# A change to a kernel

A Trainium2 kernel in raw Bass. Each change is traced through the code before it is run; then its result is given, and at the end why.

## The inputs

From the reference program:

~~~python
D_MODEL = 1024
BATCH = 1
SEQ = 512
DEPTH = 2
DEC_BATCH = 8
DEC_SEQ = 1
PAST_LEN = 4096
PAGE_SIZE = 128
N_MIXERS = 2
N_A_LAYERS = (DEPTH + 1) // 2
N_B_LAYERS = DEPTH // 2
D_CONV = D_MODEL
CONV_A_W = 3
D_RNN = D_MODEL
N_RG_BLOCKS = 8
RG_BLOCK = D_RNN // N_RG_BLOCKS
CONV_B_W = 4
RG_C = 8.0
N_GROUPS = 4
EXP_PER_GROUP = 8
N_EXPERTS = N_GROUPS * EXP_PER_GROUP
TOP_K = 2
D_EXPERT = 512
MOE_BLOCK = 128
ALPHA = (2.0 * DEPTH) ** 0.25
BETA = (8.0 * DEPTH) ** -0.25
LN_EPS = 1e-5
kernel_name = "hybrid_shortconv_rglru_hmoe_step"
~~~

The reference program's inputs, by name, type and shape:

~~~text
x_prompt: float32 [1, 512, 1024]
x_sample: float32 [8, 1, 1024]
state_conv_a: float32 [1, 8, 2, 1024]
state_conv_b: float32 [1, 8, 3, 1024]
state_h: float32 [1, 8, 1024]
a_w_in: float32 [1, 1024, 3072]
a_conv_w: float32 [1, 3, 1024]
a_w_out: float32 [1, 1024, 1024]
b_w_in: float32 [1, 1024, 2048]
b_conv_w: float32 [1, 4, 1024]
b_conv_b: float32 [1, 1024]
b_gate_a_w: float32 [1, 8, 128, 128]
b_gate_a_b: float32 [1, 1024]
b_gate_x_w: float32 [1, 8, 128, 128]
b_gate_x_b: float32 [1, 1024]
b_lambda: float32 [1, 1024]
b_w_out: float32 [1, 1024, 1024]
ln1_g: float32 [2, 1024]
ln1_b: float32 [2, 1024]
ln2_g: float32 [2, 1024]
ln2_b: float32 [2, 1024]
moe_w_group: float32 [2, 1024, 4]
moe_w_expert: float32 [2, 1024, 32]
moe_w_gate: float32 [2, 32, 1024, 512]
moe_w_up: float32 [2, 32, 1024, 512]
moe_w_down: float32 [2, 32, 512, 1024]
~~~

## The kernel

This version passes the check below. Parts that the changes do not touch are left out, as marked.

~~~python
from contextlib import ExitStack
import concourse.bass as bass
from concourse import mybir
F32 = mybir.dt.float32
BF16 = mybir.dt.bfloat16
I32 = mybir.dt.int32
ALU = mybir.AluOpType
ACT = mybir.ActivationFunctionType
AX = mybir.AxisListType.X
P = 128
D = 1024
KT = D // P
SEQ = 512
DEC = 8
T = SEQ + DEC
TT = 104
NT = T // TT
LAST = SEQ - (NT - 1) * TT
HALF = T // 2
DEPTH = 2
# ... lines 21 to 27 left out
NE = GROUPS * EPG
TOPK = 2
FE = 512
FT = FE // P
FH = FE // 2
ROWS = 64
CAP = 48
# ... lines 35 to 37 left out
RING = 9
SLOT = KT * FE
# ... lines 40 to 53 left out
R_B1 = R_G1 + DEPTH
R_G2 = R_B1 + DEPTH
# ... lines 56 to 58 left out
U_OUT = 2
POS_IN = (0, U_IN[0] + U_OUT + 3 * NE)
POS_OUT = (POS_IN[0] + U_IN[0], POS_IN[1] + U_IN[1])
POS_EXP = (POS_OUT[0] + U_OUT, POS_OUT[1] + U_OUT)
UNROLL = 3
HEAD = UNROLL
FIRST_BANK = (0, 2, 4, 6, 0)
FIRST_ORDER = (0, 2, 1, 3, 4)
WARM = 12
# ... lines 68 to 74 stand in the diff
    if pos == 0:
        return 1
    if pos < U_IN[0]:
        return 3
    return 2 if POS_IN[1] <= pos < POS_OUT[1] else 1
# ... lines 80 to 86 stand in the diff
        def sb(name, shape, dt=F32):
            return ctx.enter_context(nc.sbuf_tensor(name, shape, dt))
        def sem(name):
            return ctx.enter_context(nc.semaphore(name))
        def sems(name, n):
            return [sem(f"{name}{i}") for i in range(n)]
        x1_dram = [nc.dram_tensor(f"x1_{l}", [T, D], F32).ap() for l in range(DEPTH)]
        rows_dram = nc.dram_tensor("yrows", [T, TOPK, D], F32).ap()
        half_rows = rows_dram.rearrange("t k (h n) -> (t k h) n", h=2)
        ring = sb("ring", [P, RING, SLOT])
        A = sb("A", [P, KT * T])
        Bt = sb("Bt", [P, KT * T])
        C = sb("C", [P, 6 * D])
# ... lines 100 to 102 left out
        gb = sb("gb", [P, 2 * DEPTH, KT])
        ident = sb("ident", [P, P])
        conv0 = sb("conv0", [P, DEPTH, KT, DEC])
        spx = sb("spx", [P, 6, KT])
        new_cols = sb("new_cols", [P, KT, 20])
        before = sb("before", [TT, TT], BF16)
        ones = sb("ones", [TT, TT], BF16)
        iota = sb("iota", [TT, max(CAP, NBLK)])
        thr = sb("thr", [TT, MAXQ])
        tokid = sb("tokid", [TT, NT])
        destid = sb("destid", [TT, TOPK, NT])
        rev = sb("rev", [TT, NE])
        ones_f = sb("ones_f", [TT, NE])
        unused = sb("unused", [TT, 2 * DEPTH])
        half_neg = sb("half_neg", [TT, NT])
        wts = sb("wts", [TT, TOPK * NT])
        idx = sb("idx", [CAP, NBLK], I32)
        cur = sb("cur", [CAP, 3], I32)
        over_i = sb("over_i", [1, OVER + 1], I32)
        stat = sb("stat", [TT, 8, NT])
        ps = ctx.enter_context(nc.psum_tensor("ps", [P, 8, 512], F32))
        xT = A[:, :].rearrange("p (k t) -> p k t", k=KT)
        hT = Bt[:, :].rearrange("p (k t) -> p k t", k=KT)
        xtok = C[:TT, 0:NT * D].rearrange("p (i d) -> p i d", i=NT)
        rowt = Bt[:NROW, 0:D]
        tmp = [C[:, i * T:(i + 1) * T] for i in range(9)]
        pad = C[:, 9 * T:10 * T + WB - 1]
        xk = [C[:TT, i * D:(i + 1) * D] for i in range(NT)]
        sq, sq_sum = C[:, T:2 * T], C[:, 0:T]
        wb = C[:, 2 * T:2 * T + KT * NC].rearrange("p (k c) -> p k c", k=KT)
        csum = C[:, 2 * T + KT * NC:2 * T + (KT + 2) * NC].rearrange("p (a c) -> p a c", a=2)
# ... lines 134 to 142 stand in the diff
            for s in shape[1:]:
                n *= s
            v = Bt[:shape[0], rt[0]:rt[0] + n]
# ... lines 146 to 158 left out
        oh = route([TT, TOPK, NT, NE])
        s5 = route([TT, 16, NT])
        ohtok = route([TT, TOPK, NT, NE])
# ... lines 162 to 165 left out
        s10 = route([TT, 12, TOPK * NT])
        cmpq = route([TT, TOPK * NT, MAXQ])
        rowhot = route([TT, TOPK * NT, CAP])
        rowover = route([TT, TOPK * NT, CAP])
        blkhot = route([TT, TOPK * NT, OVER])
# ... lines 171 to 176 stand in the diff
        picked = sb("picked", [TT, NT, NE], BF16)
        dest = Bt[:CAP, rt[0]:rt[0] + 2 * NBLK].bitcast(I32).rearrange("p (h b) -> p h b", h=2)
        assert rt[0] + 2 * NBLK <= 7 * 512, rt[0]
        xg = [A[:ROWS, i * D:(i + 1) * D] for i in range(UNROLL)]
        xgT = A[:, 3 * D:3 * D + KT * ROWS].rearrange("p (k t) -> p k t", k=KT)
        gated = C[:, 5 * D:5 * D + FH]
        hidT = C[:, 5 * D + FH:5 * D + FH + FT * ROWS]
        yo = [A[:, 3 * D + KT * ROWS:4 * D], Bt[:, 7 * 512:8 * 512], C[:, 5 * D + 512:6 * D]]
# ... lines 185 to 197 left out
        L = range(DEPTH)
# ... lines 199 to 223 left out
        lt_act = sem("lt_act")
        norm_ok = sem("norm_ok")
# ... lines 226 to 231 stand in the diff
        xT_dve = sem("xT_dve")
        xT_act = sem("xT_act")
        final_out = sem("final_out")
        g_mul = [sem(f"g_mul{l}") for l in L]
        v_mul = [sem(f"v_mul{l}") for l in L]
        var_ok = sem("var_ok")
        rstd_ok = sem("rstd_ok")
        x_done = sem("x_done")
        x_done2 = sem("x_done2")
# ... lines 241 to 250 left out
        idx_ok = [sem(f"idx_ok{l}") for l in L]
        over_done = [sem(f"over_done{l}") for l in L]
        gath = [sem(f"gath{l}_{j}") for l in L for j in range(UNROLL)]
        t_mm = [sem(f"t_mm{l}") for l in L]
        t_sb = [sem(f"t_sb{l}") for l in L]
# ... lines 256 to 258 left out
        y_mm = [sem(f"y_mm{l}") for l in L]
        y_act = [sem(f"y_act{l}") for l in L]
        h_mm = [sem(f"h_mm{l}") for l in L]
        h_sb = [sem(f"h_sb{l}") for l in L]
        y_out = sems("y_out", UNROLL)
# ... lines 264 to 268 left out
        v_gu = [sem(f"v_gu{l}") for l in L]
        v_silu = [sem(f"v_silu{l}") for l in L]
        v_hid = [sem(f"v_hid{l}") for l in L]
        v_y = [sem(f"v_y{l}") for l in L]
        v_ya = [sem(f"v_ya{l}") for l in L]
# ... lines 274 to 279 stand in the diff
        w_in1 = a["b_w_in"][0].rearrange("(k p) (j m q) -> p k j m q", k=KT, j=2, m=KT // 2)
        w_out = [w[0].rearrange("(k p) n -> p k n", p=P) for w in (a["a_w_out"], a["b_w_out"])]
# ... lines 282 to 291 left out
        def all_rows_out(engine, l):
            for j in range(UNROLL):
# ... lines 294 to 296 left out
        def _(sp):
            def room(pos, off=0):
                if pos >= RING:
                    sp.wait_ge(freed, pos - RING + 1 + off)
            def expert(l, pos, e, off=0):
                for u, w in enumerate((gates, ups, downs)):
                    room(pos + u, off)
                    s = ring_slot(pos + u)
                    out = ring[:, s, :] if u < 2 else ring[:, s, :].rearrange("p (m n) -> p m n", m=FT)
                    sp.dma_start(out, w[l][e]).then_inc(loaded[s], 16)
            def input_unit0(c):
                for j in range(3):
                    out = ring[:, ring_slot(c), :KT * 3 * P].rearrange("p (k j q) -> p k j q", k=KT, j=3)
                    sp.dma_start(out[:, :, j, :], w_in0[:, :, j, c, :]).then_inc(loaded[ring_slot(c)], 16)
            def rows_back(l):
                all_rows_out(sp, l)
                sp.wait_ge(scaled, l + 1)
                for i in range(NT):
                    sp.dma_start(picks[l][i], rows_dram[i * TT:(i + 1) * TT]).then_inc(rows_in_sb[i], 16)
            def first_unit(j):
                out = ring[:, 0, :KT * 3 * P].rearrange("p (k j q) -> p k j q", k=KT, j=3)
                sp.dma_start(out[:, :, j, :], w_in0[:, :, j, 0, :]).then_inc(first_in[2 - j] if j else loaded[0], 16)
            def input_unit1(m):
                pos = POS_IN[1] + m
                room(pos)
                for j in range(2):
                    out = ring[:, ring_slot(pos), :].rearrange("p (k j q) -> p k j q", k=KT, j=2)
                    sp.dma_start(out[:, :, j, :], w_in1[:, :, j, m, :]).then_inc(loaded[ring_slot(pos)], 16)
            def prompt_in(i):
                sp.dma_start(xtok[:, i, :], a["x_prompt"][0, i * TT:(i + 1) * TT, :]).then_inc(x_in[i], 16)
            prompt_in(0)
            prompt_in(1)
            sp.dma_start(xtok[:LAST, NT - 1, :], a["x_prompt"][0, SEQ - LAST:, :]).then_inc(x_in[NT - 1], 16)
# ... lines 330 to 332 left out
            for l in L:
                if l == 0:
# ... lines 335 to 343 stand in the diff
                    for j, w in enumerate((w_ga, w_gx)):
                        out = ring[:, ring_slot(pos), j * D:(j + 1) * D].rearrange("p (n q) -> p n q", n=KT)
                        sp.dma_start(out, w).then_inc(loaded[ring_slot(pos)], 16)
                    router_weights(sp, 1)
                for u in range(U_OUT):
                    pos = POS_OUT[l] + u
                    room(pos)
# ... lines 351 to 376 stand in the diff
            rows_back(1)
        @block.gpsimd
        def _(pool):
            n = [0]
            def step(ins):
                n[0] += 1
                ins.then_inc(pool_c, 1)
                pool.wait_ge(pool_c, n[0])
            step(pool.memset(ident[:, :], 0.0))
            step(pool.memset(before[:, :], 1.0))
            pool.affine_select(out=ident[:, :], in_=ident[:, :], compare_op=ALU.not_equal, fill=1.0,
# ... lines 388 to 393 stand in the diff
            pool.memset(wr[:, :, NC:NC + 1], 1.0).then_inc(consts, 1)
            pool.memset(wr[:, :, NC + 1:], 0.0).then_inc(consts, 1)
            pool.memset(wsq[:, :NC + 1], 0.0).then_inc(consts, 1)
            pool.memset(wsq[:, NC + 1:], 1.0).then_inc(consts, 1)
            pool.iota(iota[:, :], pattern=[[1, max(CAP, NBLK)]], base=0, channel_multiplier=0,
                      allow_small_or_imprecise_dtypes=True).then_inc(consts, 1)
            pool.iota(thr[:, :], pattern=[[CAP, MAXQ]], base=CAP, channel_multiplier=0,
# ... lines 401 to 403 left out
            pool.iota(destid[:, :, :], pattern=[[2, TOPK], [4 * TT, NT]], base=-NODEST, channel_multiplier=4,
# ... lines 405 to 408 left out
            for l in L:
                pool.wait_ge(var_ok, l + 1 + l * NT)
                pool.tensor_tensor(stat[:, 3, :], stat[:, 2, :], half_neg[:, :], ALU.pow).then_inc(rstd_ok, 1)
                pool.wait_ge(x1_out, 16 * NT * (l + 1))
                pool.wait_ge(turned1, NT * (l + 1))
                pool.wait_ge(idx_ok[l], 1)
                def gather(e):
                    if e >= UNROLL:
                        pool.wait_ge(t_mm[l], e - UNROLL + 1)
                    pool.indirect_dma_start(
                        out=xg[e % UNROLL][:CAP], out_offset=None, in_=x1_dram[l],
                        in_offset=bass.IndirectOffsetOnAxis(ap=idx[:, e:e + 1], axis=0),
                        bounds_check=T - 1, oob_is_err=False,
                    ).then_inc(gath[UNROLL * l + e % UNROLL], 16)
                def scatter(rows, where, done):
                    for nh in range(2):
                        pool.indirect_dma_start(
                            out=half_rows, out_offset=bass.IndirectOffsetOnAxis(ap=where(nh), axis=0),
# ... lines 427 to 444 stand in the diff
                    with pool.Fori(0, n_over) as o:
# ... lines 446 to 450 left out
                        pool.indirect_dma_start(
                            out=xg[0][:CAP], out_offset=None, in_=x1_dram[l],
                            in_offset=bass.IndirectOffsetOnAxis(ap=cur[:, 0:1], axis=0),
                            bounds_check=T - 1, oob_is_err=False,
# ... lines 455 to 457 left out
                        scatter(yo[0], lambda nh: cur[:, 1 + nh:2 + nh], v_out[l])
# ... lines 459 to 461 left out
                for i in range(NT):
# ... lines 463 to 471 stand in the diff
                for k in range(KT):
# ... lines 473 to 482 left out
            def turn_tile(x, bank0, q, i):
                xv = x.rearrange("r (k p) -> r k p", k=KT)
                for k in range(KT):
                    mm = pe.transpose(ps[:, bank0 + k // 4, (k % 4) * TT:(k % 4 + 1) * TT], xv[:, k, :],
                                      ident[:TT, :TT])
                return mm
            def warm(n):
                for _ in range(n):
                    pe.matmul(ps[:, 3, :P], ident[:, :], ident[:, :], start=True, stop=True)
            def conv_product(c, j, n, hf, first=False):
                s = ring_slot(c)
                return product(ps[:, 2 * (n % 4) + hf, :HALF],
                               lambda k: ring[:, s, (k * 3 + j) * P:(k * 3 + j + 1) * P],
# ... lines 496 to 546 left out
            for l in L:
# ... lines 548 to 591 left out
                def turn_token(i):
                    if i >= 3:
                        pe.wait_ge(xn_done, 2 * NT * l + i - 2)
# ... lines 595 to 601 left out
                for u in range(U_OUT):
                    pe.wait_ge(loaded[ring_slot(POS_OUT[l] + u)], load_target(POS_OUT[l] + u))
# ... lines 604 to 651 left out
                pe.wait_ge(xn_done, 2 * NT * l + NT)
# ... lines 653 to 656 left out
                def overflow_rows():
                    def sums(at, n_, lhs, rhs):
                        for c in range(TOPK * NT):
                            mm = pe.matmul(ps[:CAP, 5, at:at + n_], lhs[:, c, :], rhs(c),
                                           start=(c == 0), stop=(c == TOPK * NT - 1))
                        return mm
                    pe.wait_ge(hot_ok, 3 * l + 2)
                    sums(64, NE, rowhot, lambda c: ohdest[:, c // NT, c % NT, :]).then_inc(idx_mm, 1)
# ... lines 665 to 667 left out
                def turn_rows(x, done, free=False):
                    xv = x.rearrange("r (p k) -> r k p", k=KT)
                    for k in range(KT):
                        mm = pe.transpose(ps[:, 0, k * ROWS:(k + 1) * ROWS], xv[:, k, :], ident[:ROWS, :ROWS])
                        if free and k == 0:
                            mm.then_inc(freed, 1)
                    mm.then_inc(done, 1)
                def project(u, slot, free, prior=True):
                    for k in range(KT):
                        for hf in range(2):
                            col = k * FE + hf * FH
                            mm = pe.matmul(ps[hf * ROWS:(hf + 1) * ROWS, 1, u * FH:(u + 1) * FH],
                                           xgT[:, k, :], ring[:, slot, col:col + FH],
                                           start=(k == 0), stop=(k == KT - 1))
# ... lines 682 to 687 stand in the diff
                        if free and c == 0:
                            mm.then_inc(freed, 1)
                    mm.then_inc(done, 1)
                def down(slot, done):
                    for m in range(FT):
                        at = (m % 2) * P + (m // 2) * ROWS
                        for nh in range(2):
                            mm = pe.matmul(ps[nh * ROWS:(nh + 1) * ROWS, 2, :], hidT[:, at:at + ROWS],
                                           ring[:, slot, m * D + nh * 512:m * D + (nh + 1) * 512],
                                           start=(m == 0), stop=(m == FT - 1))
                    mm.then_inc(done, 1)
                def expert(e, e0, trip=0, more=True, first=False):
                    pos = POS_EXP[l] + 3 * e0
                    slots = [ring_slot(pos + u) for u in range(3)]
                    pe.wait_ge(t_sb[l], e + 1)
                    pe.wait_ge(loaded[slots[0]], load_target(pos) + trip * 16)
                    project(0, slots[0], True, prior=not first)
                    pe.wait_ge(loaded[slots[1]], load_target(pos + 1) + trip * 16)
                    b = (e0 + 1) % UNROLL
                    if more:
                        pe.wait_ge(gath[UNROLL * l + b], 16 * ((e0 + 1) // UNROLL + 1) + trip * 16)
                    project(1, slots[1], False).then_inc(gu_mm[l], 1)
                    if more:
                        turn_rows(xg[b], t_mm[l], True)
                    if first:
                        overflow_rows()
                    pe.wait_ge(hid_ok[l], e + 1)
                    turn_hidden(h_mm[l], not more)
                    pe.wait_ge(loaded[slots[2]], load_target(pos + 2) + trip * 16)
# ... lines 717 to 736 stand in the diff
                        pe.wait_ge(v_gath[l], o * 16 + 16)
                        pe.matmul(ps[:ROWS, 1, :ROWS], ident[:, :ROWS], ident[:, :ROWS], start=True, stop=True)
# ... lines 739 to 754 stand in the diff
                            pe.wait_ge(xT_act, i - 1)
                        turn_tile(xk[i], 4 + 2 * (i % 2), 1, i).then_inc(turned2, 1)
# ... lines 757 to 763 stand in the diff
            n = [0]
            def step(ins):
                n[0] += 1
                ins.then_inc(act_c, 1)
                act.wait_ge(act_c, n[0])
# ... lines 769 to 780 left out
            rows_in(R_G1, DEPTH, a["ln1_g"])
            rows_in(R_B1, DEPTH, a["ln1_b"])
# ... lines 783 to 804 left out
            for l in L:
# ... lines 806 to 835 left out
                def norm_loads(q):
                    g, b = (a["ln1_g"], a["ln1_b"]) if q % 2 == 0 else (a["ln2_g"], a["ln2_b"])
                    act.dma_start(gain, g[l:l + 1, :].broadcast_to([TT, D])).then_inc(par_in, 16)
                    act.dma_start(shift, b[l:l + 1, :].broadcast_to([TT, D])).then_inc(par_in, 16)
# ... lines 840 to 844 left out
                n_new = (10, 20)[l]
                act.wait_ge(h_done[l], KT)
# ... lines 847 to 852 stand in the diff
                if l == 0:
                    act.dma_start(na_p[0, 0], new_rows[0:2]).then_inc(state_out, 16)
# ... lines 855 to 865 left out
                for i in range(NT):
                    act.wait_ge(turned1, NT * l + i + 1)
                    act.activation(xk[i].rearrange("r (a b) -> r a b", a=2), ps[:TT, 2 * (i % 3):2 * (i % 3) + 2, :],
                                   ACT.Identity, bias=stat[:, 4, i:i + 1], scale=stat[:, 3, i:i + 1]).then_inc(xn_done, 1)
                    act.wait_ge(xn_done, 2 * NT * l + i + 1)
                    act.dma_start(x1_dram[l][i * TT:(i + 1) * TT, :], xk[i]).then_inc(x1_out, 16)
# ... lines 872 to 876 left out
                def expert(e, e0, trip=0):
                    act.wait_ge(gu_mm[l], e + 1)
                    act.wait_ge(hid_ok[l], e)
                    act.activation(gated, ps[:, 1, :FH], ACT.Silu).then_inc(silu_ok[l], 1)
                    act.wait_ge(y_mm[l], e + 1)
                    j = e0 % UNROLL
                    if e0 >= UNROLL:
                        act.wait_ge(y_out[j], rows_target(l, j, e0 // UNROLL) + trip * 32)
                    act.activation(yo[j], ps[:, 2, :], ACT.Copy).then_inc(y_act[l], 1)
# ... lines 886 to 892 stand in the diff
                        norm_loads(2 * l + 1)
                with act.Fori(0, TRIPS) as i:
                    for j in range(UNROLL):
                        expert(i * UNROLL + (HEAD + j), HEAD + j, i)
                for e in TAIL:
                    expert(e, e)
                act.wait_ge(idx_ok[l], 2)
                n_over = act.value_load(over_i[0:1, OVER:OVER + 1], min_val=0, max_val=OVER)
                with act.If(n_over > 0):
                    all_rows_out(act, l)
                    with act.Fori(0, n_over) as o:
                        act.wait_ge(v_gu[l], o + 1)
                        act.activation(gated, ps[:, 1, :FH], ACT.Silu).then_inc(v_silu[l], 1)
                        act.wait_ge(v_y[l], o + 2)
# ... lines 907 to 912 stand in the diff
                                   accum_out=stat[:, 6, i:i + 1]).then_inc(sq2_ok, 1)
                def normal(i):
                    act.wait_ge(norm_ok, l + 1 + l * NT + i + 1)
                    act.activation(xk[i], xk[i], ACT.Identity, bias=stat[:, 4, i:i + 1],
# ... lines 917 to 925 stand in the diff
                    rows = prompt_rows(i)
                    act.wait_ge(x_done2, i + 1)
                    act.dma_start(y_prompt[0, i * TT:i * TT + rows, :], xk[i][:rows]).then_inc(final_out, 16)
                    if rows < TT:
                        act.dma_start(y_sample[:, 0, :], xk[i][rows:]).then_inc(final_out, 16)
                spread(0)
# ... lines 932 to 941 stand in the diff
            act.wait_ge(state_out, 16 * 8)
        @block.vector
        def _(dve):
            n = [0]
            def step(ins):
                n[0] += 1
                ins.then_inc(dve_c, 1)
                dve.wait_ge(dve_c, n[0])
            def tsc(out, x, s1, op, s2=None, op1=None):
                return dve.tensor_scalar(out, x, s1, s2, op, op1) if op1 else dve.tensor_scalar(out, x, s1, None, op)
            tt, stt = dve.tensor_tensor, dve.scalar_tensor_tensor
# ... lines 953 to 961 left out
            step(tsc(spx[:, 3, :], lam, -1.0, ALU.mult))
# ... lines 963 to 975 left out
            tsc(y, y, -RG_C, ALU.mult).then_inc(lam_ok, 1)
            def state_taps(l, r_state, r_w, taps):
                out = conv0[:, l, :, :]
                for w in range(taps):
                    st = feat[:, :, r_state + w:r_state + DEC * taps:taps]
# ... lines 981 to 1011 left out
            def st(r, i):
                return stat[:, r, i:i + 1]
            for l in L:
                if l == 1:
                    R, I, DEC_A, TH, G1 = tmp[2], tmp[3], tmp[4], tmp[5], tmp[8]
                    dve.wait_ge(xn_done, 2 * NT)
                    dve.wait_ge(turned2, NT)
                    dve.memset(pad[:, :WB - 1], 0.0).then_inc(pad_ok, 1)
                    def conv(c):
# ... lines 1021 to 1029 left out
                        stt(x, pad[:, WB - 1:], tap(R_WB + 3, c), G1, ALU.mult, ALU.add).then_inc(xc_done, 1)
                        dve.wait_ge(xc_done, c + 1)
                    def recurrence(c):
# ... lines 1033 to 1043 left out
                        stt(R, R, -1.0, TH, ALU.add, ALU.mult).then_inc(sq_in, 1)
# ... lines 1045 to 1052 left out
                        stt(hT[:, c, :], G1, 0.5, TH, ALU.mult, ALU.mult).then_inc(h_done[1], 1)
# ... lines 1054 to 1065 left out
                for m in range(KT):
                    dve.wait_ge(out_mm, KT * l + m + 1)
                    stt(halves(xT[:, m, :]), halves(xT[:, m, :]), ALPHA, banks(PAIR[m]), ALU.mult, ALU.add).then_inc(zT_done, 1)
                    if m == 0:
                        dve.wait_ge(wr_in, 32 * (l + 1))
                        dve.wait_ge(gb_in, 16 * 2 * DEPTH)
# ... lines 1072 to 1092 left out
                tsc(stat[:, 2, :], stat[:, 2, :], 0.0, ALU.max, LN_EPS, ALU.add).then_inc(var_ok, 1)
                step(tt(lgm, by_token(stat[:, 0, :]), by_logit(0), ALU.mult))
                step(tt(lg, raw[:, :, :NC], lgm, ALU.subtract))
                dve.wait_ge(rstd_ok, l + 1 + l * NT)
                stt(stat[:, 4, :], stat[:, 0, :], -1.0, stat[:, 3, :], ALU.mult, ALU.mult).then_inc(norm_ok, 1)
# ... lines 1098 to 1101 left out
                def v10(k):
                    return s10[:, k, :]
                def over(v, n_):
                    return v.unsqueeze(2).broadcast_to([TT, NT, n_])
                def over10(v, n_):
                    return v.unsqueeze(2).broadcast_to([TT, TOPK * NT, n_])
                def ranks(n_):
                    return rev[:, NE - n_:].unsqueeze(1).broadcast_to([TT, NT, n_])
                def by_expert(v):
                    return v.rearrange("p k i e -> p (k i) e")
# ... lines 1112 to 1127 left out
                tt(picked[:, :, :], oh[:, 0], oh[:, 1], ALU.add).then_inc(pick_ok, 1)
                for k in range(TOPK):
                    step(tt(ohtok[:, k], oh[:, k], over(tokid[:, :], NE), ALU.mult))
                tt(v5(7), v5(5), v5(4), ALU.subtract).then_inc(d_ok, 1)
                tt(gsh, gl, over(v5(0), GROUPS), ALU.subtract).then_inc(gsh_ok, 1)
# ... lines 1133 to 1144 left out
                tsc(idx[:, :NE], ps[:CAP, 5, :NE], float(NOROW), ALU.add).then_inc(idx_ok[l], 1)
# ... lines 1146 to 1163 left out
                def overflow():
# ... lines 1165 to 1185 left out
                    for nh in range(2):
                        tsc(dest[:, nh, :NE], ps[:CAP, 5, 64:64 + NE], float(NODEST + nh), ALU.add)
                        tsc(dest[:, nh, NE:], ps[:CAP, 5, 192:192 + OVER], float(NODEST + nh), ALU.add)
                    dve.tensor_copy(over_i[:, OVER:], cum[0:1, NE - 1:])
                    tsc(over_i[:, :OVER], s10[0:1, 8:12, :].rearrange("p a b -> p (a b)")[:, :OVER], float(NE - 1),
                        ALU.min).then_inc(idx_ok[l], 1)
                def turned_rows(done, half, ready, v):
                    dve.wait_ge(done, v)
                    tt(xgT, ps[:, 0, :KT * ROWS].rearrange("p (k t) -> p k t", k=KT),
                       gb[:, 2 * l, :].unsqueeze(2).broadcast_to([P, KT, ROWS]), ALU.mult).then_inc(half, 1)
                    dve.wait_ge(half, v)
                    tt(xgT, xgT, gb[:, 2 * l + 1, :].unsqueeze(2).broadcast_to([P, KT, ROWS]), ALU.add).then_inc(ready, 1)
                def hidden(ready):
                    tt(gated, gated, ps[:, 1, FH:2 * FH], ALU.mult).then_inc(ready, 1)
                def turned_hidden(ready):
                    dve.tensor_copy(hidT, ps[:, 4, :FT * ROWS]).then_inc(ready, 1)
                def expert(e, more=True):
                    dve.wait_ge(silu_ok[l], e + 1)
                    hidden(hid_ok[l])
                    dve.wait_ge(h_mm[l], e + 1)
                    dve.wait_ge(y_mm[l], e)
                    turned_hidden(h_sb[l])
                    if more:
                        turned_rows(t_mm[l], g_mul[l], t_sb[l], e + 2)
# ... lines 1210 to 1219 stand in the diff
                        step(tsc(shift, shift, ALPHA, ALU.mult))
# ... lines 1221 to 1226 stand in the diff
                with dve.Fori(0, TRIPS) as i:
# ... lines 1228 to 1237 stand in the diff
                        hidden(v_hid[l])
                        dve.wait_ge(v_hmm[l], o + 1)
                        turned_hidden(v_hsb[l])
# ... lines 1241 to 1253 stand in the diff
                    dve.wait_ge(sq2_ok, NT * l + i + 1)
                    tsc(st(2, i), st(6, i), LN_EPS, ALU.add).then_inc(var_ok, 1)
                def scaling(i):
                    dve.wait_ge(rstd_ok, n2 + i + 1)
# ... lines 1258 to 1287 stand in the diff
    import numpy as np
    import concourse.bacc as bacc
# ... lines 1290 to 1300 left out
~~~

## The check

Each version is built for the chip and then run in the instruction-level simulator with its race detector on. The run must end, and the outputs must be finite and agree with the reference within bounds. A version can fail by a data race, a semaphore race, a deadlock, NaN or inf, wrong values, a read of memory that it has not written, or a refusal by the build. The simulator fills memory that was never written with NaN and refuses most reads of bytes that still belong to an earlier tile.

## Change 1, to the kernel above

~~~diff
--- before.py
+++ after.py
@@ -68,7 +68,8 @@
 PAIR = (0, 1, 2, 1, 2, 0, 1, 2)
 NC = GROUPS + NE
 TRIPS = (NE - HEAD - 1) // UNROLL
-TAIL = range(HEAD + TRIPS * UNROLL, NE)
+TAIL = range(HEAD + TRIPS * UNROLL, NE - 1)
+END = NE - 1
 def ring_slot(pos):
     return pos % RING
 def unit_dmas(pos):
@@ -80,7 +81,7 @@
 def load_target(pos):
     return sum(16 * unit_dmas(p) for p in range(pos % RING, pos + 1, RING))
 def rows_target(l, j, n):
-    return 32 * (l * len(range(j, NE, UNROLL)) + n)
+    return 32 * (l * len(range(j, END, UNROLL)) + n)
 def build(nc, a, outs):
     y_prompt, y_sample, na_p, na_s, nb_p, nb_s, nh_p, nh_s = outs
     with ExitStack() as ctx:
@@ -134,9 +135,9 @@
         lT = C[:NC + 2, 3 * T:4 * T]
         new_rows = C[:20, 5 * D:6 * D]
         gain, shift = Bt[:TT, 0:D], Bt[:TT, D:2 * D]
-        spare = [ring[:TT, ring_slot(POS_EXP[1] + u), v * 2 * D:(v + 1) * 2 * D] for u in range(2) for v in range(2)]
-        picks = [[v.rearrange("t (k d) -> t k d", k=TOPK) for v in (*spare, last)]
-                 for last in (Bt[:TT, 0:2 * D], A[:TT, 0:2 * D])]
+        picks = [[ring[:TT, ring_slot(POS_EXP[l] + 3 * (END - 1) + i // 2), (i % 2) * 2 * D:(i % 2 + 1) * 2 * D]
+                  .rearrange("t (k d) -> t k d", k=TOPK) for i in range(NT)] for l in range(DEPTH)]
+        zeros = C[:TT, 5 * D + 256:5 * D + 768]
         rt = [0]
         def route(shape):
             n = 1
@@ -171,6 +172,8 @@
         big8 = route([TT, NE, MAXQ])
         prod = route([TT, TOPK, NT * NE])
         ohdest = ohtok
+        hotend = prod.rearrange("p k n -> p (k n)").rearrange("p (i s) -> p i s", i=NT)
+        endT = Bt[:, 2 * D:2 * D + T]
         blkdest = big8.rearrange("p a b -> p (a b)")[:, :TOPK * NT * OVER].rearrange("p (c o) -> p c o", o=OVER)
         lgm = rowover.rearrange("p a b -> p (a b)")[:, :NT * NC].rearrange("p (i c) -> p i c", i=NT)
         ovcmp = Bt[0:1, 0:OVER * NE].rearrange("p (a b) -> p a b", a=OVER)
@@ -226,6 +229,7 @@
         xn_done = sem("xn_done")
         x1_out = sem("x1_out")
         mean_ok = sem("mean_ok")
+        dev_ok = sem("dev_ok")
         sq2_ok = sem("sq2_ok")
         turned1 = sem("turned1")
         turned2 = sem("turned2")
@@ -274,6 +278,12 @@
         v_hmm = [sem(f"v_hmm{l}") for l in L]
         v_hsb = [sem(f"v_hsb{l}") for l in L]
         v_out = [sem(f"v_out{l}") for l in L]
+        zero_ok = sem("zero_ok")
+        zero_out = sem("zero_out")
+        end_ok = sem("end_ok")
+        end_mm = sem("end_mm")
+        endT_ok = sem("endT_ok")
+        last_mm = sem("last_mm")
         rows_in_sb = sems("rows_in_sb", NT)
         state_out = sem("state_out")
         w_in0 = a["a_w_in"][0].rearrange("(k p) (j m q) -> p k j m q", k=KT, j=3, m=KT)
@@ -335,9 +345,10 @@
                     for c in range(1, KT):
                         input_unit0(c)
                 else:
+                    rows_back(0)
                     for m in range(KT // 2):
-                        if m == 2:
-                            rows_back(0)
+                        if m == KT // 2 - 1:
+                            sp.wait_ge(sq2_ok, NT)
                         input_unit1(m)
                     pos = POS_IN[1] + KT // 2
                     room(pos)
@@ -351,26 +362,29 @@
                     out = ring[:, ring_slot(pos), :].rearrange("p (k n) -> p k n", k=KT // 2)
                     sp.dma_start(out, w_out[l][:, u * KT // 2:(u + 1) * KT // 2, :]).then_inc(loaded[ring_slot(pos)], 16)
                 if l == 0:
+                    sp.wait_ge(zero_ok, 1)
+                    for i in range(NT):
+                        sp.dma_start(rows_dram[i * TT:(i + 1) * TT].rearrange("t k (h n) -> t (k h) n", h=2),
+                                     zeros.unsqueeze(1).broadcast_to([TT, 2 * TOPK, 512])).then_inc(zero_out, 16)
                     sp.dma_start(na_s[0, :, 0, :], a["state_conv_a"][0, :, 1, :]).then_inc(state_out, 16)
                     sp.dma_start(nb_s[0, :, 0:2, :], a["state_conv_b"][0, :, 1:3, :]).then_inc(state_out, 16)
-                if l == 1:
-                    sp.wait_ge(sq2_ok, NT)
                 for e in range(HEAD):
                     expert(l, POS_EXP[l] + 3 * e, e)
                 with sp.Fori(0, TRIPS) as i:
                     for j in range(UNROLL):
                         expert(l, POS_EXP[l] + 3 * (HEAD + j), i * UNROLL + (HEAD + j), i * (3 * UNROLL))
-                for e in TAIL:
+                for e in (*TAIL, END):
                     expert(l, POS_EXP[l] + 3 * e, e)
                 sp.wait_ge(idx_ok[l], 2)
                 n_over = sp.value_load(over_i[0:1, OVER:OVER + 1], min_val=0, max_val=OVER)
                 with sp.If(n_over > 0):
-                    sp.wait_ge(y_mm[l], NE)
+                    sp.wait_ge(y_mm[l], END)
                     with sp.Fori(0, n_over) as o:
                         sp.wait_ge(v_y[l], o + 1)
                         e = sp.value_load(over_i[0:1, bass.ds(o, 1)], min_val=0, max_val=NE - 1)
                         for u, w in enumerate((gates, ups, downs)):
-                            out = ring[:, u, :] if u < 2 else ring[:, u, :].rearrange("p (m n) -> p m n", m=FT)
+                            s = ring_slot(POS_EXP[l] + 3 * (END - 1) + u)
+                            out = ring[:, s, :] if u < 2 else ring[:, s, :].rearrange("p (m n) -> p m n", m=FT)
                             sp.dma_start(out, w[l][e]).then_inc(v_load[l], 16)
                     sp.wait_ge(over_done[l], 1)
                 sp.nop()
@@ -388,6 +402,7 @@
                                base=0, pattern=[[-1, P]], channel_multiplier=1).then_inc(consts, 1)
             pool.affine_select(out=before[:, :], in_=before[:, :], compare_op=ALU.is_gt, fill=0.0,
                                base=0, pattern=[[1, TT]], channel_multiplier=-1).then_inc(consts, 1)
+            pool.memset(zeros, 0.0).then_inc(zero_ok, 1)
             pool.memset(ones[:, :], 1.0).then_inc(consts, 1)
             pool.memset(half_neg[:, :], -0.5).then_inc(consts, 1)
             pool.memset(ones_f[:, :], 1.0).then_inc(consts, 1)
@@ -427,18 +442,19 @@
                             in_=rows[nh * ROWS:nh * ROWS + CAP, :], in_offset=None,
                             bounds_check=2 * TOPK * T - 1, oob_is_err=False,
                         ).then_inc(done, 16)
-                for e in range(NE + UNROLL + 1):
+                for e in range(END + UNROLL + 1):
                     if e < NE:
                         gather(e)
                     if e == UNROLL + 1:
                         pool.wait_ge(idx_ok[l], 2)
+                        pool.wait_ge(zero_out, 16 * NT)
                     if e > UNROLL:
                         d = e - UNROLL - 1
                         pool.wait_ge(y_act[l], d + 1)
                         scatter(yo[d % UNROLL], lambda nh: dest[:, nh, d:d + 1], y_out[d % UNROLL])
                 n_over = pool.value_load(over_i[0:1, OVER:OVER + 1], min_val=0, max_val=OVER)
                 with pool.If(n_over > 0):
-                    pool.wait_ge(t_mm[l], NE)
+                    pool.wait_ge(t_mm[l], END)
                     def settle(j):
                         pool.tensor_tensor(unused[:, 2 * l + j:2 * l + j + 1], half_neg[:, :1], half_neg[:, :1],
                                            ALU.mult).then_inc(v_cur[l], 1)
@@ -463,9 +479,6 @@
                     pool.wait_ge(var_ok, (l + 1) + l * NT + i + 1)
                     pool.tensor_tensor(stat[:, 3, i:i + 1], stat[:, 2, i:i + 1], half_neg[:, :1],
                                        ALU.pow).then_inc(rstd_ok, 1)
-                    if l == 1 and i >= 1:
-                        pool.wait_ge(x_done, i)
-                        pool.tensor_tensor(xk[i - 1], xk[i - 1], shift, ALU.add).then_inc(x_done2, 1)
         @block.tensor
         def _(pe):
             def product(bank, lhs, rhs, first=False):
@@ -682,6 +695,7 @@
                             if free and (k, hf) in (((0, 0),) * prior + ((KT - 1, 1),)):
                                 mm.then_inc(freed, 1)
                     return mm
+                spare = [ring_slot(POS_EXP[l] + 3 * (END - 1) + u) for u in range(3)]
                 def turn_hidden(done, free=False):
                     for c in range(2):
                         mm = pe.transpose(ps[:, 4, c * P:(c + 1) * P], gated[:, c * P:(c + 1) * P], ident[:, :])
@@ -717,20 +731,29 @@
                     pe.wait_ge(h_sb[l], e + 1)
                     pe.wait_ge(y_act[l], e)
                     down(slots[2], y_mm[l])
+                def turn_end():
+                    pe.wait_ge(end_ok, l + 1)
+                    for i in range(NT):
+                        for h in range(2):
+                            mm = pe.matmul(ps[h * ROWS:(h + 1) * ROWS, 6 + i // 4, (i % 4) * TT:(i % 4 + 1) * TT],
+                                           hotend[:, i, :], ident[:TT, :TT], start=True, stop=True)
+                    mm.then_inc(end_mm, 1)
                 warm(WARM)
                 pe.wait_ge(gath[UNROLL * l], 16)
                 turn_rows(xg[0], t_mm[l])
                 for e in range(HEAD):
                     expert(e, e, first=(e == 0))
+                    if e == 1:
+                        turn_end()
                 with pe.Fori(0, TRIPS) as i:
                     for j in range(UNROLL):
                         expert(i * UNROLL + (HEAD + j), HEAD + j, i)
                 for e in TAIL:
-                    expert(e, e, more=(e < NE - 1))
+                    expert(e, e, more=(e < END - 1))
                 pe.wait_ge(idx_ok[l], 2)
                 n_over = pe.value_load(over_i[0:1, OVER:OVER + 1], min_val=0, max_val=OVER)
                 with pe.If(n_over > 0):
-                    pe.wait_ge(y_act[l], NE)
+                    pe.wait_ge(y_act[l], END)
                     pe.matmul(ps[:ROWS, 1, :ROWS], ident[:, :ROWS], ident[:, :ROWS], start=True,
                               stop=True).then_inc(v_y[l], 1)
                     with pe.Fori(0, n_over) as o:
@@ -739,16 +762,33 @@
                         turn_rows(xg[0], v_tmm[l])
                         pe.wait_ge(v_tsb[l], o + 1)
                         pe.wait_ge(v_load[l], o * 48 + 48)
-                        project(0, 0, False)
-                        project(1, 1, False).then_inc(v_gu[l], 1)
+                        project(0, spare[0], False)
+                        project(1, spare[1], False).then_inc(v_gu[l], 1)
                         pe.wait_ge(v_hid[l], o + 1)
                         turn_hidden(v_hmm[l])
                         pe.wait_ge(v_hsb[l], o + 1)
-                        down(2, v_y[l])
+                        down(spare[2], v_y[l])
                         pe.wait_ge(v_ya[l], o + 1)
                 pe.nop()
-                if l == 0:
-                    for i in range(NT):
+                pe.wait_ge(gath[UNROLL * l + END % UNROLL], 16 * (END // UNROLL + 1))
+                turn_rows(xg[END % UNROLL], t_mm[l])
+                expert(END, END, more=False)
+                def add_end(i):
+                    if i >= 2:
+                        pe.wait_ge(mean_ok, NT * l + i - 1)
+                    for nh in range(2):
+                        r = slice(nh * ROWS, (nh + 1) * ROWS)
+                        mm = pe.matmul(ps[:TT, 2 * (i % 2) + nh, :], endT[r, i * TT:(i + 1) * TT], yo[END % UNROLL][r, :],
+                                       start=True, stop=True)
+                    mm.then_inc(last_mm, 1)
+                pe.wait_ge(endT_ok, l + 1)
+                pe.wait_ge(y_act[l], NE)
+                add_end(0)
+                add_end(1)
+                for i in range(NT):
+                    if i + 2 < NT:
+                        add_end(i + 2)
+                    if l == 0:
                         pe.wait_ge(xn_done, NT + i + 1)
                         if i >= 2:
                             pe.wait_ge(xT_dve, i - 1)
@@ -757,7 +797,7 @@
                         if i in (3, 4):
                             pe.wait_ge(xT_dve, 3)
                             pe.wait_ge(xT_act, 3)
-                            pe.wait_ge(y_act[0], NE)
+                            pe.wait_ge(mean_ok, NT)
                             input_product(0, i - 3, 0)
         @block.scalar
         def _(act):
@@ -847,6 +887,8 @@
                 for m in range(3):
                     square(m)
                 act.wait_ge(st_mm, l + 1)
+                if l == 0:
+                    act.wait_ge(zero_out, 16 * NT)
                 act.activation(new_rows[:n_new].rearrange("r (a b) -> r a b", a=2), ps[:n_new, 0:2, :],
                                ACT.Copy).then_inc(st_sb, 1)
                 act.wait_ge(st_sb, l + 1)
@@ -886,7 +928,7 @@
                 for e in range(HEAD):
                     expert(e, e)
                     if e == 0:
-                        act.wait_ge(idx_ok[l], 2)
+                        act.wait_ge(end_ok, l + 1)
                         norm_loads(2 * l)
                     if e == 2 and l == 1:
                         act.wait_ge(scaled, l + 1)
@@ -907,6 +949,7 @@
                         act.activation(yo[0], ps[:, 2, :], ACT.Copy).then_inc(v_ya[l], 1)
                         act.wait_ge(v_out[l], o * 32 + 32)
                 act.nop()
+                expert(END, END)
                 def spread(i):
                     act.wait_ge(mean_ok, NT * l + i + 1)
                     act.activation(picks[l][i][:, 0, :], xk[i], ACT.Square, bias=stat[:, 5, i:i + 1], scale=1.0 / 32,
@@ -917,9 +960,9 @@
                                    scale=stat[:, 3, i:i + 1]).then_inc(xn_done, 1)
                 def into_xT(i):
                     act.wait_ge(turned2, i + 1)
-                    for k in range(4, KT):
+                    for k in range(3, KT):
                         mm = act.activation(xT[:, k, i * TT:(i + 1) * TT],
-                                            ps[:, 5 + 2 * (i % 2), (k - 4) * TT:(k - 3) * TT], ACT.Identity,
+                                            ps[:, 4 + 2 * (i % 2) + k // 4, (k % 4) * TT:(k % 4 + 1) * TT], ACT.Identity,
                                             bias=feat[:, k, R_B2:R_B2 + 1], scale=feat[:, k, R_G2:R_G2 + 1])
                     mm.then_inc(xT_act, 1)
                 def result(i):
@@ -932,10 +975,11 @@
                 for i in range(NT):
                     if i + 1 < NT:
                         spread(i + 1)
-                    normal(i)
-                    if l == 0 and i >= 1:
-                        into_xT(i - 1)
-                    if l == 1 and i >= 1:
+                    if l == 0:
+                        normal(i)
+                        if i >= 1:
+                            into_xT(i - 1)
+                    elif i >= 1:
                         result(i - 1)
                 into_xT(NT - 1) if l == 0 else result(NT - 1)
             act.wait_ge(final_out, 16 * (NT + 1))
@@ -1210,10 +1254,24 @@
                 def residual(i):
                     step(tt(xk[i], xk[i], gain, ALU.mult))
                     return stt(xk[i], xk[i], ALPHA, shift, ALU.mult, ALU.add)
+                def end_rows():
+                    step(tt(v10(4), by_expert(oh)[:, :, END], wts[:, :], ALU.mult))
+                    tt(rowhot, rowhot, over10(v10(4), CAP), ALU.mult)
+                    step(tsc(v10(5), v10(6), -1.0, ALU.mult, 1.0, ALU.add))
+                    step(tt(v10(4), v10(4), v10(5), ALU.mult))
+                    tt(wts[:, :], wts[:, :], v10(4), ALU.subtract)
+                    dve.memset(hotend[:, :, CAP:], 0.0)
+                    tt(hotend[:, :, :CAP], rowhot[:, :NT, :], rowhot[:, NT:, :], ALU.add).then_inc(end_ok, 1)
+                def end_turned():
+                    dve.wait_ge(end_mm, l + 1)
+                    dve.tensor_copy(endT[:, :4 * TT], ps[:, 6, :4 * TT])
+                    dve.tensor_copy(endT[:, 4 * TT:], ps[:, 7, :TT]).then_inc(endT_ok, 1)
                 turned_rows(t_mm[l], g_mul[l], t_sb[l], 1)
                 overflow()
                 for e in range(HEAD):
                     expert(e)
+                    if e == 0:
+                        end_rows()
                     if e == 1:
                         dve.wait_ge(par_in, 32 * (l + 1))
                         dve.wait_ge(x1_out, 16 * NT * (l + 1))
@@ -1221,6 +1279,7 @@
                         for i in range(2):
                             residual(i)
                     if e == 2:
+                        end_turned()
                         for i in range(2, NT):
                             ins = residual(i)
                         ins.then_inc(scaled, 1)
@@ -1228,10 +1287,10 @@
                     for j in range(UNROLL):
                         expert(i * UNROLL + (HEAD + j))
                 for e in TAIL:
-                    expert(e, more=(e < NE - 1))
+                    expert(e, more=(e < END - 1))
                 n_over = dve.value_load(over_i[0:1, OVER:OVER + 1], min_val=0, max_val=OVER)
                 with dve.If(n_over > 0):
-                    dve.wait_ge(y_mm[l], NE)
+                    dve.wait_ge(y_mm[l], END)
                     with dve.Fori(0, n_over) as o:
                         turned_rows(v_tmm[l], v_mul[l], v_tsb[l], o + 1)
                         dve.wait_ge(v_silu[l], o + 1)
@@ -1241,13 +1300,18 @@
                         dve.wait_ge(v_out[l], o * 32 + 32)
                     dve.memset(stat[:, 7, :], 0.0).then_inc(over_done[l], 1)
                 dve.nop()
+                turned_rows(t_mm[l], g_mul[l], t_sb[l], NE)
+                expert(END, more=False)
                 n2 = l + 1 + l * NT
                 def first_choice(i):
                     dve.wait_ge(rows_in_sb[i], 16 * (l + 1))
                     step(stt(xk[i], picks[l][i][:, 0, :], wts[:, i:i + 1], xk[i], ALU.mult, ALU.add))
                 def second_choice(i):
-                    z = xk[i]
-                    step(stt(z, picks[l][i][:, 1, :], wts[:, NT + i:NT + i + 1], z, ALU.mult, ALU.add, accum_out=st(0, i)))
+                    step(stt(xk[i], picks[l][i][:, 1, :], wts[:, NT + i:NT + i + 1], xk[i], ALU.mult, ALU.add))
+                def last_expert(i):
+                    dve.wait_ge(last_mm, NT * l + i + 1)
+                    z = xk[i].rearrange("r (a b) -> r a b", a=2)
+                    step(stt(z, ps[:TT, 2 * (i % 2):2 * (i % 2) + 2, :], 1.0, z, ALU.mult, ALU.add, accum_out=st(0, i)))
                     tsc(st(1, i), st(0, i), -1.0 / D, ALU.mult)
                     tsc(st(5, i), st(0, i), -1.0 / (32 * D), ALU.mult).then_inc(mean_ok, 1)
                 def variance(i):
@@ -1258,30 +1322,36 @@
                     tt(st(4, i), st(1, i), st(3, i), ALU.mult).then_inc(norm_ok, 1)
                 def into_xT(i):
                     dve.wait_ge(turned2, i + 1)
-                    for k in range(4):
+                    for k in range(3):
                         mm = tsc(xT[:, k, i * TT:(i + 1) * TT], ps[:, 4 + 2 * (i % 2), k * TT:(k + 1) * TT],
                                  feat[:, k, R_G2:R_G2 + 1], ALU.mult, feat[:, k, R_B2:R_B2 + 1], ALU.add)
                     mm.then_inc(xT_dve, 1)
-                def affine(i):
+                def deviation(i):
                     if i == 0:
                         dve.wait_ge(par_in, 32 * 3)
-                    dve.wait_ge(xn_done, 3 * NT + i + 1)
-                    tt(xk[i], xk[i], gain, ALU.mult).then_inc(x_done, 1)
-                    if i == NT - 1:
-                        dve.wait_ge(x_done, NT)
-                        dve.wait_ge(x_done2, NT - 1)
-                        tt(xk[i], xk[i], shift, ALU.add).then_inc(x_done2, 1)
-                for i in range(NT + 2):
+                    dve.wait_ge(mean_ok, NT * l + i + 1)
+                    stt(picks[l][i][:, 1, :], xk[i], st(1, i), gain, ALU.add, ALU.mult).then_inc(dev_ok, 1)
+                def affine(i):
+                    dve.wait_ge(rstd_ok, n2 + i + 1)
+                    dve.wait_ge(dev_ok, i + 1)
+                    stt(xk[i], picks[l][i][:, 1, :], st(3, i), shift, ALU.mult, ALU.add).then_inc(x_done2, 1)
+                for i in range(NT + 3):
                     if i < NT:
                         first_choice(i)
-                    if 1 <= i <= NT:
-                        variance(i - 1)
+                    if l == 0 and 2 <= i <= NT + 1:
+                        scaling(i - 2)
                     if i < NT:
                         second_choice(i)
                     if 1 <= i <= NT:
-                        scaling(i - 1)
-                    if i >= 2:
-                        into_xT(i - 2) if l == 0 else affine(i - 2)
+                        last_expert(i - 1)
+                        if l == 1:
+                            deviation(i - 1)
+                    if l == 0 and i >= 3:
+                        into_xT(i - 3)
+                    if l == 1 and 2 <= i <= NT + 1:
+                        affine(i - 2)
+                    if 1 <= i <= NT:
+                        variance(i - 1)
 _OUTS = [(1, SEQ, D), (DEC, 1, D), (1, 1, WA - 1, D), (1, DEC, WA - 1, D), (1, 1, WB - 1, D),
          (1, DEC, WB - 1, D), (1, 1, D), (1, DEC, D)]
 def kernel(**inputs):
~~~

### Trace

1. Hunks in order.
 - Constants: `TAIL` becomes [30], `END` = 31, `rows_target` counts to 31.
 - `picks` moves to ring slots; `zeros`, `hotend` (over `prod`) and `endT` (Bt 2048..2567) appear; semaphores are added.
 - SP: `rows_back(0)` moves first, `sq2_ok` is waited at m=3, zero DMAs go to `rows_dram`, and overflow weights use expert 30's slots.
 - Pool: memset of `zeros`, 31 scatters, no final shift add.
 - PE: `turn_end` (banks 6, 7), late expert 31, `add_end` (banks 0..3).
 - ACT: `zero_out` and `end_ok` waits, late expert, `into_xT` over k=3..7, no layer 1 `normal`.
 - DVE: `end_rows`, `end_turned`, `last_expert`, `deviation`, new `affine`, `into_xT` over k=0..2, new tail order.

2. Slots. `POS_EXP` = (10, 113). Expert 30 sits at 100..102 (slots 1, 2, 3) in layer 0 and 203..205 (slots 5, 6, 7) in layer 1. Expert 31 sits in 4, 5, 6 and then 8, 0, 1. Neither `picks` nor overflow weights touch expert 31. One slot is 4096 columns, two picks of 2048, so tile 4 uses half the third slot. Input units 106, 107, 108 use slots 7, 8, 0; unit 109 uses slot 1 and first waits `sq2_ok` 5, after the last square into picks. Closed.

3. Could `freed` lose a count? Expert 30 with `more=False` frees prior, gate and up (through `turn_hidden`). Expert 31's first matmul frees expert 30's down slot. `TRIPS` is 9, so experts 3..29 loop. The total is unchanged.

4. `t_mm`: the first turn gives 1, experts 0..29 give 31, the late `turn_rows` gives 32, and DVE waits for `NE`=32. The gather of 31 goes to xg[1], count 16*11=176, which PE waits for. Overflow rewrites xg[0] after `t_mm` 31 and leaves xg[1] alone.

5. Scatters: e runs to 34, d to 30. `y_out` gets 11, 10, 10 scatters per layer, the lengths of `range(j, END, UNROLL)`. ACT's expert 31 waits for 32*(10l+10) on j=1, exactly those issued. The body of `all_rows_out` is left out; no count there can be checked.

6. Zeros: Pool fills C 5376..5887, SP waits `zero_ok`, and ACT waits `zero_out` 80 before `new_rows`. Pool waits the same 80 before its first scatter. In layer 1 unscattered rows hold layer 0's finite values, with weight zero. Closed.

7. Is `rowhot` altered while PE reads it? `end_rows` follows DVE `expert(0)`, which waits `h_mm` 1; PE issues `overflow_rows` before that transpose, and the Trainium skill's TensorE page says matmuls complete in program order. It closes. `v10(6)` is set in omitted lines, so its meaning as an overflow flag is not judged.

8. `hotend` has 320/5 = 64 columns. Columns 48..63 are memset and the rest written before `end_ok`. PE writes both 64-partition halves, 416 columns in bank 6 and 104 in bank 7. `endT` is therefore filled on 128 partitions before `endT_ok`. The visible route sizes alone put `prod` and `dest` late in Bt; exact offsets depend on omitted lines. ACT's norm loads wait for `end_ok` and write 0..2047.

9. `add_end(i)`: K=64 at partitions 0 and 64, output [104, 512] in banks 0/1 or 2/3. The two row tiles use different banks. Banks are free: PE has waited `y_act` 32, and tile 2 waits `mean_ok` 1 (6 in layer 1). `last_expert` has one PSUM input.

10. Layer 0 tail for a cycle. DVE trip 3: scaling(1), last_expert(2), into_xT(0), variance(2). Trip 4 supplies mean 4, then needs turned2 2; PE turn 1 needs normal(1), whose scaling was trip 3. Trip 5 needs `last_mm` 5, issued at PE i=2, and gives mean 5 before into_xT(2). PE's `mean_ok` 5 wait at i=3 is met. Trips 6 and 7 finish tiles 3 and 4. No cycle.

11. Layer 1 tail: deviation(i-1) waits the mean, writes picks half 1 after second_choice stepped its read, and ACT squares into half 0. affine(i-2) waits `rstd_ok` from the previous trip's variance; that follows the square's read of xk. `result` waits `x_done2` i+1, five increments in all. Closed.

12. Now the changed split of `into_xT`. For tile 0, PE fills banks 4 and 5 and increments `turned2` to 1. DVE: `dve.wait_ge(turned2, i + 1)`, then k=0..2 from `ps[:, 4 + 2 * (i % 2), ...]`, bank 4 columns 0..311. ACT: `act.wait_ge(turned2, i + 1)`, then k=3 from `ps[:, 4 + 2 * (i % 2) + k // 4, ...]`, bank 4 columns 312..415. Before, DVE had bank 4 and ACT bank 5.

13. Does anything order the two? `xT_dve` and `xT_act` are waited only by PE before it reuses the banks at i+2. ACT runs spread(i+2) and normal(i+1) ahead, DVE runs last_expert(i+2); neither waits on the other's `into_xT`. Tile 1 repeats this in bank 6, tile 4 in bank 4. For tile 4 ACT reads after normal(4) and into_xT(3), DVE in trip 7 after into_xT(3): both may be waiting when `turned2` reaches 5. Columns are disjoint, but bank and partitions 0..127 are shared. The skill's PSUM page says ScalarE read against VectorE read on one bank and quadrant raises a collision, even at disjoint columns, and returns wrong data. The access is unprotected.

14. Weighing: counts, slots and waits close everywhere they are printed. The one fault found is an unordered ACT/DVE pair in banks 4 and 6 in layer 0's tail. It involves only reads, so a detector concerned only with writes would let it through, and the values would be right there. As a hardware rule it is a bank conflict, so that is the forecast, with real doubt. For a pass, the riskiest other access is `add_end` over `endT`, closed by `endT_ok` and `y_act`.

Verdict before the run: it fails with a data race (chance of passing: 49 in 100).

### Result

The version failed with a data race.

~~~text
PsumBankConflict: PSUM bank conflict (core 0): Activation READ(ps) and the earlier DVE READ(ps) both use PSUM bank 4, partitions 0-31, and nothing orders them: the earlier instruction is DVE instruction #358 and engine Activation is only synchronized with DVE instructions through #355.
Prior Instruction I-5206 : DVE TensorScalarPtr out=[dt.float32@A_set+1040:[[4160, 128], [1, 104]]] in=[dt.float32@ps_set+2256:[[4096, 128], [1, 104]], dt.float32@feat_set+193:[[520, 128], [1, 1]], dt.float32@feat_set+194:[[520, 128], [1, 1]]] op0=AluOpType.mult reverse0=False op1=AluOpType.add reverse1=False apply_transpose=False is_tensor_scalar_addr=False is_scalar_tensor_tensor=False is_tensor_tensor_scan=False negate_second_output=False  update:S[xT_dve]++1
Current Instruction I-4256 : ACT Activation wait:S[turned2]>=1 out=[dt.float32@A_set+1560:[[4160, 128], [1, 104]]] in=[dt.float32@ps_set+2360:[[4096, 128], [1, 104]], dt.float32@feat_set+259:[[520, 128], [1, 1]], dt.float32@feat_set+258:[[520, 128], [1, 1]], 0] func=ActivationFunctionType.Identity 
~~~

## Trying a fix

Step 13 found it: DVE's k=2 read and Activation's k=3 read share bank 4, both enabled by `turned2`. Five 104-column blocks exceed a 512-column bank, so the 3/5 split straddles. The repair returns these lines to four blocks and one bank per engine, covering bank 6 too.

~~~diff
--- before.py
+++ after.py
@@ -961,7 +961,7 @@
                 def into_xT(i):
                     act.wait_ge(turned2, i + 1)
-                    for k in range(3, KT):
+                    for k in range(4, KT):
                         mm = act.activation(xT[:, k, i * TT:(i + 1) * TT],
-                                            ps[:, 4 + 2 * (i % 2) + k // 4, (k % 4) * TT:(k % 4 + 1) * TT], ACT.Identity,
+                                            ps[:, 5 + 2 * (i % 2), (k - 4) * TT:(k - 3) * TT], ACT.Identity,
                                             bias=feat[:, k, R_B2:R_B2 + 1], scale=feat[:, k, R_G2:R_G2 + 1])
                     mm.then_inc(xT_act, 1)
@@ -1323,5 +1323,5 @@
                 def into_xT(i):
                     dve.wait_ge(turned2, i + 1)
-                    for k in range(3):
+                    for k in range(4):
                         mm = tsc(xT[:, k, i * TT:(i + 1) * TT], ps[:, 4 + 2 * (i % 2), k * TT:(k + 1) * TT],
                                  feat[:, k, R_G2:R_G2 + 1], ALU.mult, feat[:, k, R_B2:R_B2 + 1], ALU.add)
~~~

DVE then reads only banks 4 and 6 and Activation only 5 and 7, while all eight blocks are still written once per tile. Each engine still increments its semaphore once per tile, so no wait changes and no cycle appears. What remains is a second fault in layer 1, which the stopped run may not have reached: `deviation`, the new `affine`, or the reuse of ring slots. Their printed waits close, so passing is more likely than not. Chance of passing: 75 in 100.

The patched version passed the check.

The patched version passed, so the check finds no further fault in either layer; it was not run on a chip. The patch cures the bank conflict by separating the engines and adds no wait. It gives up the move of k=3 to ACT; the rest of the change stays. Another place to mend, not run: keep the 3/5 split and let ACT wait for `xT_dve` at `i + 1` before k=3.

## Why change 1 failed

The deciding rule, from the PSUM page of the Trainium skill and enforced by the check, is that two engines on one bank and quadrant need an order, reads included. Before the change the lines needed no wait between the engines, because `into_xT` gave each engine a bank of its own. A chip would be harmed when the reads overlap: the page gives `PSUM_COLLISION` and wrong data. This kernel on a chip: not run.

The trace in hindsight. The forecast was right, and steps 12 and 13 decided it. The result settles step 14's doubt, "a detector concerned only with writes would let it through": this one reports two reads.

One sentence of step 13 says too much: PE waits for `xT_dve` and `xT_act` not only before it reuses the banks at i+2, but also at count 3 before `input_product`. Those waits hold PE and do not order the two reads of one tile, so the step's conclusion stands.

Steps 5, 7 and 8 left points resting on omitted lines: `all_rows_out`, `v10(6)` and the route offsets. The patched version passed with all three as they stand.

To carry over. When a change moves a PSUM access from one engine to another, compute the bank of every moved slice: where two engines then access one bank and quadrant, something must order them, for two reads and for disjoint columns too.
